# A change to a kernel

A Trainium2 kernel in Tile. Each change is traced through the code before it is run; then its result is given, and at the end why.

## The inputs

From the reference program:

~~~python
D_MODEL = 1024
BATCH = 1
SEQ = 1024
DEPTH = 4
N_MIXERS = 4
EPS = 1e-6
CONV_WIDTH = 1024
CONV_K = 3
FOX_HEADS = 8
FOX_HEAD_DIM = 128
FOX_WIDTH = FOX_HEADS * FOX_HEAD_DIM
Q_BLOCK = 128
GDN_HEADS = 8
GDN_HEAD_DIM = 128
GDN_WIDTH = GDN_HEADS * GDN_HEAD_DIM
GDN_CONV_K = 4
GDN_CHUNK = 64
SWA_HEADS = 16
SWA_KV_HEADS = 4
SWA_GROUP = SWA_HEADS // SWA_KV_HEADS
SWA_HEAD_DIM = 64
SWA_WIDTH = SWA_HEADS * SWA_HEAD_DIM
SWA_KV_WIDTH = SWA_KV_HEADS * SWA_HEAD_DIM
WINDOW = 128
ROPE_THETA = 10000.0
N_CONV_LAYERS = (DEPTH + 3) // 4
N_FOX_LAYERS = (DEPTH + 2) // 4
N_GDN_LAYERS = (DEPTH + 1) // 4
N_SWA_LAYERS = DEPTH // 4
kernel_name = "hybrid_interleaved_mixers"
_drawn_inputs = setup_inputs
def setup_inputs(seed: int = 0) -> dict:
    key = jax.random.key(seed)
    ks = jax.random.split(key, 24)
    f32 = jnp.float32
    D = D_MODEL
    def lin(k, shape):
        return jax.random.normal(k, shape, f32) * (shape[-2] ** -0.5)
    x = jax.random.normal(ks[0], (BATCH, SEQ, D), f32)
    offset = jax.random.randint(ks[1], (BATCH, 1), 0, 1024, dtype=jnp.int32)
    positions = offset + jnp.arange(SEQ, dtype=jnp.int32)[None, :]
    norm_w = 1.0 + 0.1 * jax.random.normal(ks[2], (DEPTH, D), f32)
    final_norm_w = 1.0 + 0.1 * jax.random.normal(ks[3], (D,), f32)
    conv_w_in = lin(ks[4], (N_CONV_LAYERS, D, 4 * CONV_WIDTH))
    conv_w_conv = jax.random.normal(ks[5], (N_CONV_LAYERS, CONV_K, CONV_WIDTH), f32) * (CONV_K ** -0.5)
    conv_w_out = lin(ks[6], (N_CONV_LAYERS, CONV_WIDTH, D))
    fox_w_in = lin(ks[7], (N_FOX_LAYERS, D, 4 * FOX_WIDTH + FOX_HEADS))
    fox_b_f = jax.random.uniform(ks[8], (N_FOX_LAYERS, FOX_HEADS), f32, 1.0, 5.0)
    fox_w_out = lin(ks[9], (N_FOX_LAYERS, FOX_WIDTH, D))
    gdn_w_in = lin(ks[10], (N_GDN_LAYERS, D, 4 * GDN_WIDTH + 2 * GDN_HEADS))
    gdn_w_conv = jax.random.normal(ks[11], (N_GDN_LAYERS, GDN_CONV_K, 3 * GDN_WIDTH), f32) * (GDN_CONV_K ** -0.5)
    gdn_a_log = jnp.log(jax.random.uniform(ks[12], (N_GDN_LAYERS, GDN_HEADS), f32, 1.0, 16.0))
    dt = jnp.exp(jax.random.uniform(ks[13], (N_GDN_LAYERS, GDN_HEADS), f32, math.log(1e-3), math.log(1e-1)))
    gdn_dt_bias = dt + jnp.log(-jnp.expm1(-dt))
    gdn_norm_w = 1.0 + 0.1 * jax.random.normal(ks[14], (N_GDN_LAYERS, GDN_HEAD_DIM), f32)
    gdn_w_out = lin(ks[15], (N_GDN_LAYERS, GDN_WIDTH, D))
    swa_w_in = lin(ks[16], (N_SWA_LAYERS, D, 2 * SWA_WIDTH + 2 * SWA_KV_WIDTH))
    swa_sinks = 0.5 * jax.random.normal(ks[17], (N_SWA_LAYERS, SWA_HEADS), f32)
    swa_w_out = lin(ks[18], (N_SWA_LAYERS, SWA_WIDTH, D))
    return {"x": x, "positions": positions, "norm_w": norm_w, "final_norm_w": final_norm_w,
            "conv_w_in": conv_w_in, "conv_w_conv": conv_w_conv, "conv_w_out": conv_w_out,
            "fox_w_in": fox_w_in, "fox_b_f": fox_b_f, "fox_w_out": fox_w_out,
            "gdn_w_in": gdn_w_in, "gdn_w_conv": gdn_w_conv, "gdn_a_log": gdn_a_log, "gdn_dt_bias": gdn_dt_bias,
            "gdn_norm_w": gdn_norm_w, "gdn_w_out": gdn_w_out,
            "swa_w_in": swa_w_in, "swa_sinks": swa_sinks, "swa_w_out": swa_w_out}
def setup_inputs(seed=0):
    import zlib
    import numpy as np
    out = dict(_drawn_inputs(seed))
    spreads = {}
    factors = {'swa_sinks': 22.402}
    for name, (base, spread) in spreads.items():
        noise = np.random.default_rng([zlib.crc32(name.encode()), seed]).standard_normal(out[name].shape)
        drawn = base * np.exp(spread * noise) if base else spread * noise
        out[name] = __import__('jax').numpy.asarray(drawn.astype(out[name].dtype))
    for name, factor in factors.items():
        out[name] = (out[name] * factor).astype(out[name].dtype)
    return out
~~~

## The kernel

This version passes the check below. Parts that the changes do not touch are left out, as marked.

~~~python
import itertools
import math
from contextlib import ExitStack
import numpy as np
import concourse.bass as bass
import concourse.tile as tile
from concourse import bass_utils, mybir
from concourse.masks import make_identity
from concourse._compat import with_exitstack
F32 = mybir.dt.float32
F32R = mybir.dt.float32r
I32 = mybir.dt.int32
# ... lines 13 to 17 left out
P = 128
D = 1024
S = 1024
NC_ = D // P
NH = 2
HT = S // NH
EPS = 1e-6
WB = 6
NB = 3
# ... lines 27 to 33 left out
class Core:
    def __init__(self, ctx, tc, a):
# ... lines 36 to 40 left out
        self.wp = ec(tc.tile_pool(name="wp", bufs=1))
        self.wk = ec(tc.tile_pool(name="wk", bufs=1))
        self.small = ec(tc.tile_pool(name="small", bufs=2))
# ... lines 44 to 55 left out
        nc.gpsimd.affine_select(out=self.cmask, in_=self.cmask, pattern=[[-1, P]], compare_op=ALU.is_ge,
                                fill=1e30, base=0, channel_multiplier=1)
        self.mhalf = self.const.tile([P, 8], F32, name="mhalf")
        nc.vector.memset(self.mhalf, -0.5)
    def params(self):
# ... lines 61 to 70 left out
        taps = self.tmp("hf", 2)[:96, :P]
# ... lines 72 to 87 left out
    def psum(self, tag, bufs=None):
        n = {"pj": 3, "tr": 2}.get(tag, 1) if bufs is None else bufs
        return self.ps.tile([P, 512], F32, name="ps_" + tag, tag=tag, bufs=n)
    def load_w(self, src, cols=P, eng=None):
        return [self.load_wk(src[j * 512:(j + 1) * 512, :], cols, eng) for j in range(2)]
    def load_wk(self, src, cols, eng=None):
        return self.split_w(self.raw_wk(src, cols), cols, eng)
    def raw_wk(self, src, cols):
        raw = self.wp.tile([P, 4, P], F32, name="wraw", bufs=3)
        self.nc.sync.dma_start(out=raw[:, :, :cols], in_=src.rearrange("(c p) n -> p c n", p=P))
        return raw
    def split_w(self, raw, cols, eng=None):
        nc = self.nc
        hi = self.wp.tile([P, 4, P], F32R, name="whi", bufs=WB)
        lo = self.wp.tile([P, 4, P], F32R, name="wlo", bufs=WB)
        nc.scalar.copy(hi[:, :, :cols], raw[:, :, :cols])
        (eng or nc.gpsimd).tensor_tensor(lo[:, :, :cols], raw[:, :, :cols], hi[:, :, :cols].bitcast(F32), op=ALU.subtract)
        return hi, lo
    def proj(self, w, half, m=P):
        return finish(self.proj_steps(w, half, m))
    def proj_steps(self, w, half, m=P, ps=None, cs=range(NC_)):
        nc = self.nc
        ps = self.psum("pj") if ps is None else ps
        for c in cs:
            hi, lo = w[c // 4]
            hi, lo = hi[:, c % 4, :m], lo[:, c % 4, :m]
# ... lines 114 to 116 left out
            nc.tensor.matmul(ps[:m, :], lo, xhi, start=False, stop=(c == NC_ - 1))
            yield 64
        return ps
    def tmp(self, name, bufs=1):
        return self.wk.tile([P, HT], F32, name=name, tag=name, bufs=bufs)
    def gate2(self, w, c, half):
        finish(self.gate2_steps(w, c, half))
    def gate2_steps(self, w, c, half):
        nc = self.nc
        ps = yield from self.proj_steps(w, half)
        y = self.Y[c][half]
        nc.scalar.activation(y, ps, AF.Tanh, scale=0.5)
        nc.vector.scalar_tensor_tensor(y, y, 1.0, ps, op0=ALU.add, op1=ALU.mult)
    def split_y(self, c, half):
        nc = self.nc
        y = self.Y[c][half]
        nc.scalar.copy(self.hhi[c][half], y)
        nc.vector.tensor_tensor(self.hlo[c][half], y, self.hhi[c][half].bitcast(F32), op=ALU.subtract)
# ... lines 135 to 141 left out
    def rms_rows(self, rs):
        nc = self.nc
        dg = self.tmp("acc").rearrange("p (b k) -> p b k", k=P)
# ... lines 145 to 150 left out
    def norm_half(self, layer, half, rs):
        nc = self.nc
        rb = self.rms_rows(rs)
        for c in range(NC_):
            hf = self.tmp("hf", 2)
            nc.vector.scalar_tensor_tensor(
                hf, self.Y[c][half], self.col("norm_w", layer * NC_ + c), rb, op0=ALU.mult, op1=ALU.mult)
            nc.scalar.copy(self.hhi[c][half], hf)
            eng = nc.gpsimd if c % 2 else nc.vector
            eng.tensor_tensor(self.hlo[c][half], hf, self.hhi[c][half].bitcast(F32), op=ALU.subtract)
    def start(self, layer, wsrc, st):
        nc = self.nc
        x = self.a["x"]
        E = mybir.EngineType
        scratch = itertools.cycle(("t", "cs", "sz"))
        xb, raws = [], []
        for b in range(8):
            xb.append(st.tile([P, D], F32, name="xb", bufs=8))
            n = 2 if b == 3 else 1
            for q in range(n):
                qs = slice(q * D // n, (q + 1) * D // n)
# ... lines 172 to 174 left out
            for i in {3: (0, 1, 2), 7: (3,)}.get(b, ()) if wsrc else ():
                raws.append(self.raw_wk(wsrc[i // 2][i % 2 * 512:(i % 2 + 1) * 512, :], P))
# ... lines 177 to 189 left out
        def arrive(half, c):
# ... lines 191 to 196 left out
            nc.scalar.copy(self.Y[c][half], pts[half][c])
        with self.tc.manual_schedule(engines={E.PE, E.Activation, E.DVE}):
            for half in range(NH):
                ssqs.append(self.small.tile([P, 4, 2], F32, name="ssq"))
            for c, t in enumerate(("sc", "sc", "ov", "pj", "pj", "pj")):
                pts[0][c] = self.psum(t, {"sc": 2}.get(t))
            for b in range(4):
                for q in range(2):
                    stats(0, b, slice(q * 512, (q + 1) * 512), q)
# ... lines 206 to 213 left out
            self.pre = [[self.split_w(raw, P, nc.vector) for raw in raws[:2]]]
            for c in range(1, AHEAD):
                arrive(0, c)
            self.pre.append([self.split_w(raw, P) for raw in raws[2:3]])
            for half in range(NH):
                lows = []
                for c in range(NC_ + 1):
                    if c < NC_:
                        hf = st.tile([P, HT], F32, name=next(scratch), bufs=2)
                        nc.vector.scalar_tensor_tensor(
                            hf, self.Y[c][half], self.col("norm_w", layer * NC_ + c), rb, op0=ALU.mult, op1=ALU.mult)
                        nc.scalar.copy(self.hhi[c][half], hf)
                        arrive(half, c + (2 if half else AHEAD))
                        lows.append((c, hf))
                    if c:
                        e, hf = lows.pop(0)
                        nc.vector.tensor_tensor(self.hlo[e][half], hf, self.hhi[e][half].bitcast(F32), op=ALU.subtract)
                    if half == 0 and c in (1, 2, 3, 4):
                        stats(1, c - 1, slice(0, D), 0)
                    if half == 0 and c == 4:
                        self.pre[1] += [self.split_w(raw, P) for raw in raws[3:]]
# ... lines 235 to 244 left out
    def out_half(self, half, wload, nxt, last):
        nc = self.nc
        acc = self.tmp("acc")
# ... lines 248 to 250 left out
        for fo in range(0 if half else 3):
            w = wload(fo)
            early.append((w, (yield from self.proj_steps(w, half, cs=range(NC_ - 1)))))
        if early:
            yield 0
        for fo in range(NC_):
            xr = self.tmp("xr", 2)
            nc.sync.dma_start(out=xr, in_=self.xd[fo][half])
            if early:
                w, ps = early.pop(0)
                ps = yield from self.proj_steps(w, half, ps=ps, cs=(NC_ - 1,))
            else:
                ps = yield from self.proj_steps(wload(fo), half)
# ... lines 264 to 269 left out
            else:
                sq = self.tmp("hf", 2)
# ... lines 272 to 275 left out
            if last and fo == 4:
                for b in range(4):
                    ots[b] = self.fin.tile([P, D], F32, name="ot", bufs=8)
                    pt = self.out_rows(half, b, 0)
                    if b % 2:
                        nc.scalar.copy(ots[b][:, 0:512], pt)
# ... lines 282 to 310 left out
def layer_conv(k, out):
    nc = k.nc
    w_in = k.a["conv_w_in"][0]
    with k.tc.tile_pool(name="cv", bufs=2) as p:
        k.start(0, [w_in[:, j * 1024:j * 1024 + P] for j in (1, 2)], p)
        for f in range(NC_):
# ... lines 317 to 319 left out
            for n in names:
                c0 = off[n] * 1024 + f * P
                w[n] = k.pre.pop(0) if k.pre else k.load_w(w_in[:, c0:c0 + P])
# ... lines 323 to 325 left out
            def one_c(h):
                ps = k.proj(w["c"], h)
                cs = p.tile([P, HT], F32, name="cs", bufs=2)
                nc.scalar.copy(cs, ps)
# ... lines 330 to 353 left out
            if f == 0:
                t = []
                for h in range(2):
                    t.append(one_v(h, one_c(h)))
# ... lines 358 to 374 left out
def layer_fox(k, out):
    nc = k.nc
    w_in = k.a["fox_w_in"][0]
    sc = 1.0 / math.sqrt(128.0)
    wload = lambda j, hd: k.load_w(w_in[:, j * 1024 + hd * P:j * 1024 + (hd + 1) * P])
    with k.tc.tile_pool(name="fx", bufs=1) as p:
        def keys(w, h):
            ps = yield from k.proj_steps(w, h)
            hi = p.tile([P, HT], F32R, name="khi", bufs=3)
            lo = p.tile([P, HT], F32R, name="klo", bufs=3)
            nc.scalar.copy(hi, ps)
            nc.vector.tensor_tensor(lo, ps, hi.bitcast(F32), op=ALU.subtract)
            return hi, lo
        def queries(w, h):
            ps = yield from k.proj_steps(w, h)
            hi = p.tile([P, HT], F32R, name="qhi", bufs=2)
            lo = p.tile([P, HT], F32R, name="qlo", bufs=2)
            nc.scalar.mul(hi, ps, -sc)
            nc.vector.scalar_tensor_tensor(lo, ps, -sc, hi.bitcast(F32), op0=ALU.mult, op1=ALU.subtract)
            return hi, lo
        def wvalues(hd):
            w = []
            c0 = 2048 + hd * P
            for j in range(4):
                rows = w_in[j * 256:(j + 1) * 256, :].rearrange("(c p) n -> p c n", p=P)
                if hd:
                    raw = k.wp.tile([P, 2, 256], F32, name="wraw", bufs=3)
                    hi = k.wp.tile([P, 2, 256], F32R, name="whi", bufs=WB)
                    lo = k.wp.tile([P, 2, 256], F32R, name="wlo", bufs=WB)
                else:
                    flat = lambda nm, dt, bufs: p.tile([P, 528], dt, name=nm, bufs=bufs).rearrange("p (c n) -> p c n", n=264)
                    raw = p.tile([P, S], F32, name="c_b" if j % 2 else "c_m", bufs=1)[:, :528].rearrange("p (c n) -> p c n", n=264)
                    hi = flat("phi" if j % 2 else "plo", F32R, 2)
                    lo = flat("lg", F32R, 5)
                    nc.sync.dma_start(out=raw[:, :, 256:264], in_=rows[:, :, 4096:4104])
                nc.sync.dma_start(out=raw[:, :, 0:256], in_=rows[:, :, c0:c0 + 256])
                nc.scalar.copy(hi, raw)
                nc.gpsimd.tensor_tensor(lo, raw, hi.bitcast(F32), op=ALU.subtract)
                w.append((hi, lo))
            return w
        def values(w, b, fl):
            n = 256 if fl is None else 264
            ps = k.psum("pj")[:, :n]
            tok = slice((b % 4) * P, (b % 4 + 1) * P)
# ... lines 419 to 425 left out
            lo = p.tile([P, 256], F32R, name="vlo", bufs=10)
            nc.scalar.mul(hi, ps[:, 0:256], 0.5)
            nc.vector.scalar_tensor_tensor(lo, ps[:, 0:256], 0.5, hi.bitcast(F32), op0=ALU.mult, op1=ALU.subtract)
            if fl is not None:
                nc.vector.tensor_copy(fl[:, b, :], ps[:, 256:264])
            return hi, lo
        wk_, wq = wload(1, 0), wload(0, 0)
        ks0 = [(yield from keys(wk_, 0))]
        qs0 = [(yield from queries(wq, 0))]
# ... lines 435 to 441 left out
        nc.gpsimd.affine_select(out=tri, in_=tri, pattern=[[1, P]], compare_op=ALU.is_ge,
                                fill=0.0, base=0, channel_multiplier=-1)
        def gates():
# ... lines 445 to 448 left out
            nc.vector.scalar_tensor_tensor(fl, fl, 0.0, ab, op0=ALU.min, op1=ALU.subtract)
# ... lines 450 to 461 left out
        for hd in range(8):
            if hd == 0:
                ks, qs = ks0, qs0
                wv = wvalues(0)
                ks.append(finish(keys(wk_, 1)))
                qs.append(finish(queries(wq, 1)))
                vs = [values(wv, b, fl) for b in range(8)]
                gates()
            else:
                wk_, wq = wload(1, hd), wload(0, hd)
                ks = [finish(keys(wk_, h)) for h in range(NH)]
# ... lines 473 to 481 left out
            wz = wload(3, hd)
# ... lines 483 to 487 left out
            for j in range(4):
                pq = []
                for i in (2 * j, 2 * j + 1):
                    pq.append(fox_probs(k, p, i, qs, ks, c_b, c_m))
                ov = k.psum("ov")
                qw = 2 * P
                for kk in range(j + 1):
# ... lines 495 to 498 left out
                    for kb in (2 * kk, 2 * kk + 1):
# ... lines 500 to 506 left out
                        offs.append((kb, off, at - off))
                    hi = p.tile([P, 528], F32R, name="phi", bufs=2)
                    lo = p.tile([P, 528], F32R, name="plo", bufs=2)
                    nc.scalar.copy(hi[:, :at], pt[:, :at])
                    nc.vector.tensor_tensor(lo[:, :at], pt[:, :at], hi[:, :at].bitcast(F32), op=ALU.subtract)
                    for kb, off, w in offs:
                        vhi, vlo = vs[kb]
                        ksl = slice((hd % 2) * P, (hd % 2 + 1) * P)
                        o = ov[:, qw - w:qw]
                        nc.tensor.matmul(o, vhi[:, ksl], hi[:, off:off + w], start=(kb == 0), stop=False)
                        nc.tensor.matmul(o, vhi[:, ksl], lo[:, off:off + w], start=False, stop=False)
# ... lines 518 to 522 left out
def fox_probs(k, p, i, qs, ks, c_b, c_m):
    nc = k.nc
    qhi, qlo = qs[i // 4]
    qsl = slice((i % 4) * P, (i % 4 + 1) * P)
# ... lines 527 to 533 left out
    for k0 in range(0, n, HT):
# ... lines 535 to 552 left out
        out.append((lg, w))
    for t, (lg, w) in enumerate(out):
# ... lines 555 to 560 left out
    return [lg for lg, _ in out]
def rope_tables(k, p):
    nc = k.nc
    tabs = [[k.dram.tile([P, HT], F32, name=f"tab{j}_{h}") for h in range(NH)] for j in range(2)]
# ... lines 565 to 592 left out
def layer_swa(k, out):
    nc = k.nc
    w_in = k.a["swa_w_in"][0]
    with k.tc.tile_pool(name="sw", bufs=1) as p:
        tab = [[p.tile([P, HT], F32, name=f"rt{j}_{h}") for h in range(NH)] for j in range(2)]
# ... lines 598 to 605 left out
        nc.gpsimd.affine_select(out=band[:, :P], in_=band[:, :P], pattern=[[1, P]], compare_op=ALU.is_gt,
                                fill=1e30, base=0, channel_multiplier=-1)
        nc.gpsimd.affine_select(out=band[:, P:], in_=band[:, P:], pattern=[[-1, P]], compare_op=ALU.is_ge,
                                fill=1e30, base=0, channel_multiplier=1)
        def rope(w, h, scale):
            ps = yield from k.proj_steps(w, h)
            a = p.tile([P, HT], F32, name="ra", bufs=2)
            if scale == 1.0:
                nc.scalar.copy(a, ps)
# ... lines 615 to 624 left out
        def values(half):
            for b in range(4 * half, 4 * half + 4):
                ps = k.psum("pj")[:, :256]
                tok = slice((b % 4) * P, (b % 4 + 1) * P)
                for c in range(NC_):
                    xhi, xlo = k.hhi[c][half][:, tok], k.hlo[c][half][:, tok]
                    hi, lo = wv[c // 2][0][:, c % 2, :], wv[c // 2][1][:, c % 2, :]
                    nc.tensor.matmul(ps, xhi, hi, start=(c == 0), stop=False)
                    nc.tensor.matmul(ps, xhi, lo, start=False, stop=False)
# ... lines 634 to 636 left out
                nc.vector.scalar_tensor_tensor(vv[b][:, :, 64:128], pv4, 0.5, vv[b][:, :, 0:64].bitcast(F32),
                                               op0=ALU.mult, op1=ALU.subtract)
        def keys(w, h):
            ka[h] = yield from rope(w, h, 1.0)
        def split_keys(m, h):
            a = ka[h]
            kh = [p.tile([P, HT], F32R, name=f"kh{v}_{h}") for v in range(2)]
            kl = p.tile([P, HT], F32R, name=f"kl_{h}")
            for u in range(2):
                src = slice(u * 64, u * 64 + 64)
                for o in range(2):
                    eng = nc.scalar.copy if o else nc.vector.tensor_copy
                    eng(kh[u][o * 64:o * 64 + 64, :], a[src, :])
                nc.vector.tensor_tensor(kl[src, :], a[src, :], kh[u][src, :].bitcast(F32), op=ALU.subtract)
            kk[m, h] = kh, kl
        def queries(w, g, h):
            odd = g // 2 % 2
            a = yield from rope(w, h, -0.125)
            pair = []
            for u in range(2):
                q = p.tile([P, HT], F32R, name="qst", bufs=4)
                src = slice(u * 64, u * 64 + 64)
                hs = slice(odd * 64, odd * 64 + 64)
                ls = slice(64 - odd * 64, 128 - odd * 64)
                nc.scalar.copy(q[hs, :], a[src, :])
                if u == odd:
                    hsrc = q[hs, :]
# ... lines 664 to 667 left out
                nc.vector.tensor_tensor(q[ls, :], a[src, :], hsrc.bitcast(F32), op=ALU.subtract)
                pair.append(q)
            qs[g, h] = pair
        wload = lambda c0: k.load_w(w_in[:, c0:c0 + P])
        ka, kk, qs, wz = {}, {}, {}, {}
        def window(g):
            n = g + 1
            yield from k.gate2_steps(wz[g], g, 1)
            if n == 8:
                return
            yield from queries(wq[n], n, 0)
            if n < 7:
                wq[n + 1] = wload((n + 1) * P)
            yield from queries(wq[n], n, 1)
            if n % 4 == 0:
                wk_ = wload(1024 + n // 4 * P)
                for h in range(NH):
                    yield from keys(wk_, h)
            wz[n] = wload(1536 + n * P)
            yield from k.gate2_steps(wz[n], n, 0)
        wk_ = wload(1024)
        wq = {0: wload(0)}
        for h in range(NH):
            yield from keys(wk_, h)
            split_keys(0, h)
            yield from queries(wq[0], 0, h)
        wv = []
        for j in range(4):
            raw = k.wp.tile([P, 2, 256], F32, name="wraw", bufs=3)
            nc.sync.dma_start(out=raw, in_=w_in[j * 256:(j + 1) * 256, 1280:1536].rearrange("(c p) n -> p c n", p=P))
            hi = k.wp.tile([P, 2, 256], F32R, name="whi", bufs=WB)
            lo = k.wp.tile([P, 2, 256], F32R, name="wlo", bufs=WB)
            nc.scalar.copy(hi, raw)
            nc.gpsimd.tensor_tensor(lo, raw, hi.bitcast(F32), op=ALU.subtract)
            wv.append((hi, lo))
        for h in range(NH):
            values(h)
        wz[0] = wload(1536)
        finish(k.gate2_steps(wz[0], 0, 0))
        wq[1] = wload(P)
        with k.tc.manual_schedule(engines={mybir.EngineType.PE}):
            blks = {}
            def stage(n):
                if n in blks and next(blks[n], None) == "end":
                    del blks[n]
            def slot(fill, units):
                bud[0] += units
                while bud[0] > 0:
                    if fill is out and held[0]:
                        bud[0] = 0
                        return
                    c = next(fill, None)
# ... lines 720 to 724 left out
            for n in range(64 + 4):
                g, i = n // 8, n % 8
                if i == 0 and g < 8:
                    if n:
                        finish(fill)
                    fill, bud[0] = window(g), 0
# ... lines 731 to 735 left out
                for s in range(3):
                    stage(n - (0, 2, 3)[s])
# ... lines 738 to 740 left out
                    if s == 2:
                        stage(n - 4)
# ... lines 743 to 745 left out
                    if g < 7:
                        slot(fill, 2 * 64 if g == 3 else 4 * 64 // 3)
                    elif g == 7:
                        if n * 3 + s < 56 * 3 + 7:
                            k.split_y(n * 3 + s - 56 * 3, 0)
                        if slot(fill, 85):
                            fill = out
# ... lines 753 to 755 left out
def swa_block(k, p, g, i, q, kk, vv, sk, band):
    nc = k.nc
    kv = g // 2
    hs = slice((kv % 2) * 64, (kv % 2) * 64 + 64)
    qsl = slice((i % 4) * P, (i % 4 + 1) * P)
# ... lines 761 to 766 left out
    for kb in kbs:
        if runs and runs[-1][0] == kb // 4:
            runs[-1][2] += P
        else:
            runs.append([kb // 4, (kb % 4) * P, P])
    for u in range(2):
        at = 0
        for h, k0, w in runs:
            kh, kl = kk[g // 4, h]
            nc.tensor.matmul(ps[:, u, at:at + w], q[u][:, qsl], kh[kv % 2][:, k0:k0 + w], start=True, stop=False)
            nc.tensor.matmul(ps[:, u, at:at + w], q[u][hs, qsl], kl[hs, k0:k0 + w], start=False, stop=True)
            at += w
    for u in range(2):
        hd = 2 * g + u
# ... lines 781 to 795 left out
    hi = p.tile([P, HT], F32R, name="phi", bufs=2)
    lo = p.tile([P, HT], F32R, name="plo", bufs=2)
    nc.scalar.copy(hi[:, :2 * n], pt[:, :2 * n])
    nc.vector.tensor_tensor(lo[:, :2 * n], pt[:, :2 * n], hi[:, :2 * n].bitcast(F32), op=ALU.subtract)
    yield
    ov = k.psum("ov")
    for j, kb in enumerate(kbs):
        for x in (hi, lo):
            nc.tensor.matmul(ov[:, :256], vv[kb][:, kv, :], x[:, j * 256:(j + 1) * 256],
                             start=(j == 0 and x is hi), stop=(j == len(kbs) - 1 and x is lo))
    o = p.tile([P, P], F32, name="o", bufs=3)
    nc.scalar.copy(o[0:64, 0:P], ov[64:128, 0:P])
    nc.scalar.copy(o[64:128, 0:P], ov[0:64, P:2 * P])
# ... lines 809 to 814 left out
class Gdn:
    def __init__(self, k, p):
        self.k, self.p = k, p
        nc = self.nc = k.nc
        self.w_in = k.a["gdn_w_in"][0]
        dt = lambda nm: [[k.dram.tile([P, HT], F32, name=f"{nm}{hd}_{h}") for h in range(NH)] for hd in range(8)]
        self.kT_d, self.kd_d, self.E_d = dt("gkT"), dt("gkd"), dt("gE")
        self.LT_d = [[k.dram.tile([4 * 129, P], F32, name=f"gLT{hd}_{h}") for h in range(NH)] for hd in range(8)]
        self.T_d = [[k.dram.tile([P, 32 * 32], F32, name=f"gT{b}_{t}") for t in range(2)] for b in range(2)]
# ... lines 824 to 826 left out
    def gate_setup(self):
        k, p, nc = self.k, self.p, self.nc
        self.wg = k.load_w(self.w_in[:, 4096:4112], 16)
# ... lines 830 to 836 left out
        nc.gpsimd.affine_select(out=self.tri, in_=self.tri, pattern=[[1, P]], compare_op=ALU.is_ge,
                                fill=0.0, base=0, channel_multiplier=-1)
        self.g_d, self.eg_d = (k.dram.tile([8, S], F32, name=n) for n in ("g_d", "eg_d"))
        self.br_d = [[k.dram.tile([1, HT], F32, name=f"gbr{hd}_{h}") for h in range(NH)] for hd in range(8)]
        self.cols = p.tile([P, 4, 8, 8], F32, name="cols")
        self.kg = p.tile([P, 16, 4], F32, name="kg")
        self.egl = p.tile([P, 8, 8], F32, name="egl")
    def gates(self):
        k, p, nc = self.k, self.p, self.nc
        pc, cols = self.pc, self.cols
        lg = []
        for h in range(NH):
            ps = yield from k.proj_steps(self.wg, h, 16)
            lg.append(p.tile([P, HT], F32, name="cv", bufs=2)[0:16])
            nc.scalar.copy(lg[h], ps[0:16, :])
        yield None
        pt = k.psum("tr")
# ... lines 854 to 860 stand in the diff
        beta = cols[:, 0]
        nc.scalar.activation(beta, lt[:, 0:8, :], AF.Tanh, scale=0.5)
        nc.vector.tensor_scalar(beta, beta, 0.5, 0.5, op0=ALU.mult, op1=ALU.add)
        nc.vector.scalar_tensor_tensor(e, x, -1.0, x, op0=ALU.mult, op1=ALU.max)
        nc.scalar.activation(e, e, AF.Exp, scale=-1.0)
        nc.vector.tensor_scalar(wt, e, 1.0, None, op0=ALU.add)
        nc.scalar.activation(q, wt, AF.Ln)
        nc.vector.scalar_tensor_tensor(wt, wt, -1.0, e, op0=ALU.add, op1=ALU.subtract)
        nc.scalar.activation(e, q, AF.Exp, scale=-1.0)
        nc.vector.tensor_tensor(e, e, wt, op=ALU.mult)
        nc.vector.scalar_tensor_tensor(x, x, 0.0, q, op0=ALU.max, op1=ALU.add)
        nc.vector.tensor_tensor(x, x, e, op=ALU.subtract)
# ... lines 873 to 878 left out
        G = tmp[:, 5]
# ... lines 880 to 883 left out
        nc.vector.tensor_tensor(flat(cols[:, 3]), ps[:, 64:128], flat(G), op=ALU.subtract)
# ... lines 885 to 887 left out
        for i, src in enumerate((G, eg)):
            nc.tensor.transpose(ps[0:64, 128 + i * P:128 + (i + 1) * P], flat(src), k.ident)
        for i, dst in enumerate((self.g_d, self.eg_d)):
            row = p.tile([P, P], F32, name="sn", bufs=3)[0:64]
            nc.vector.tensor_copy(row, ps[0:64, 128 + i * P:128 + (i + 1) * P])
            nc.sync.dma_start(out=dst.rearrange("h (b t) -> (h b) t", t=P), in_=row)
        yield None
    def col(self, q, hd, h):
        return self.cols[:, q, hd, h * 4:(h + 1) * 4]
    def colb(self, q, hd, h):
# ... lines 898 to 904 stand in the diff
        cb = p.tile([P, HT + 3], F32, name="cb", bufs=2)
        nc.scalar.copy(cb[:, 3:], ps)
        if h == 0:
            nc.vector.memset(cb[:, 0:3], 0.0)
            self.halo[grp] = p.tile([P, 3], F32, name="halo", bufs=3)
            nc.gpsimd.tensor_copy(self.halo[grp], cb[:, HT:HT + 3])
        else:
            nc.gpsimd.tensor_copy(cb[:, 0:3], self.halo[grp])
        u = p.tile([P, HT], F32, name="cu", bufs=2)
# ... lines 914 to 919 stand in the diff
            self.final = nc.vector.scalar_tensor_tensor(o, o, 1.0, u, op0=ALU.add, op1=ALU.mult)
        else:
            nc.scalar.activation(o, u, AF.Silu)
        return o
    def to_tokens(self, t):
        pt = self.k.psum("tr")
        for c in range(4):
            self.nc.tensor.transpose(pt[:, c * P:(c + 1) * P], t[:, c * P:(c + 1) * P], self.k.ident)
        return pt.rearrange("p (c d) -> p c d", d=P)
    def sumsq(self, pt, name):
        nc, p = self.nc, self.p
        ss = p.tile([P, 4], F32, name=name, bufs=3)
        for c in range(4):
            jk = p.tile([P, P], F32, name="jk", bufs=1)
            nc.scalar.activation(jk, pt[:, c, :], AF.Square, accum_out=ss[:, c:c + 1])
        return ss
    def decay(self, hd, h):
        p, nc = self.p, self.nc
        b4 = lambda t: t.rearrange("p (c d) -> p c d", d=P)
# ... lines 939 to 960 stand in the diff
        nc.gpsimd.tensor_tensor(rk, rk, k.mhalf[:, 0:4], op=ALU.pow)
# ... lines 962 to 984 stand in the diff
            nc.tensor.matmul(pa[:, cs], kr[:, cs], kr[:, cs], start=True, stop=True)
# ... lines 986 to 993 stand in the diff
        if hd % 4 == 0 and h == 0:
            self.U = self.p.tile([P, 32, 32], F32, name="sU", bufs=2)
        at = (hd % 4) * 32 + h * 16
        src = self.LT_d[hd][h]
        diag = bass.AP(tensor=src.tensor, offset=src.offset, ap=[[32 * 129, 16], [P, 32], [1, 32]])
        self.nc.sync.dma_start(out=self.U[at:at + 16], in_=diag)
    def solve(self, b, U):
        p, nc = self.p, self.nc
        T = p.tile([P, 32, 32], F32, name="sT")
# ... lines 1003 to 1005 left out
        for i in range(1, 32):
            step = HT // i
            for n0 in range(0, i, step):
                n1 = min(i, n0 + step)
# ... lines 1010 to 1021 left out
    def advance(self, b, n):
        if b not in self.sol:
            self.sol[b] = self.solve(b, self.U)
        for _ in range(n):
            if next(self.sol[b], 0) == 0:
                break
    def loads(self, hd, h):
        k, p, nc = self.k, self.p, self.nc
        LT = p.tile([P, HT], F32, name="LT", bufs=3)
        nc.sync.dma_start(out=LT.rearrange("p (c i) -> p c i", i=P), in_=self.chunks(self.LT_d[hd][h]))
        TT = p.tile([P, 4, P], F32, name="TT", bufs=NB)
        nc.gpsimd.memset(TT, 0.0)
        T1 = p.tile([P, 4, 64], F32, name="T1", bufs=1)
        nc.gpsimd.memset(T1, 0.0)
        base = (hd % 4) * 32 + h * 16
        for q in range(4):
            qs = slice(32 * q, 32 * q + 32)
            src = [self.T_d[hd // 4][t][base:base + 16, :].rearrange("(c q) (r n) -> q r c n", q=4, n=32)[q] for t in range(2)]
            nc.sync.dma_start(out=TT[qs, :, qs], in_=src[1])
            if q < 3:
                nc.sync.dma_start(out=T1[qs, :, 32:64] if q == 1 else T1[qs, :, 0:32], in_=src[0])
        kT = p.tile([P, HT], F32, name="kT", bufs=NB)
        nc.sync.dma_start(out=kT, in_=self.kT_d[hd][h])
        return LT, TT, T1, kT
    def merge(self, LT, TT, T1):
        k, p, nc = self.k, self.p, self.nc
        LT = LT.rearrange("p (c i) -> p c i", i=P)
        ps = k.psum("pj")
        v32 = lambda a, rows: ps[rows, a:a + 128].rearrange("p (c n) -> p c n", n=32)
        fst = [slice(64 * q, 64 * q + 32) for q in range(2)]
        snd = [slice(64 * q + 32, 64 * q + 64) for q in range(2)]
# ... lines 1053 to 1064 left out
        nc.scalar.copy(T1[snd[0], :, 0:32], v32(128, snd[0]))
        for q in range(2):
            nc.scalar.copy(TT[fst[q], :, snd[q]], v32(128, fst[q]))
        yield 40
        lo, up = slice(0, 64), slice(64, 128)
        v64 = lambda rows: ps[rows, 256:512].rearrange("p (c n) -> p c n", n=64)
        for c in range(4):
            nc.tensor.matmul(v64(up)[:, c, :], LT[lo, c, up], T1[lo, c, :], start=True, stop=True)
# ... lines 1073 to 1075 left out
        for c in range(4):
            nc.tensor.matmul(v64(lo)[:, c, :], Q6[up, c, :], TT[up, c, up], start=True, stop=True)
        nc.scalar.copy(TT[lo, :, up], v64(lo))
        yield 44
    def wload(self, j, hd):
        if hd < 8:
            self.w[j] = self.k.load_w(self.w_in[:, j * 1024 + hd * P:j * 1024 + (hd + 1) * P])
    def prepare(self, hd, h):
        k, p, nc = self.k, self.p, self.nc
        hs = slice(h * HT, (h + 1) * HT)
        LT, TT, T1, kT = self.ahead.pop(0)
        E = p.tile([P, HT], F32, name="LT", bufs=3)
        nc.sync.dma_start(out=E, in_=self.E_d[hd][h])
        eg = p.tile([P, HT], F32, name="LT", bufs=3)
        nc.sync.dma_start(out=eg, in_=self.eg_d[hd:hd + 1, hs].broadcast_to([P, HT]))
        mg = self.merge(LT, TT, T1)
        def mixed(steps, vals, every):
            n = 0
            while True:
                try:
                    yield next(steps)
# ... lines 1097 to 1099 left out
                if n == vals:
                    yield from self.values()
                if every and n % every == 0:
                    yield from itertools.islice(mg, 1)
        first = hd + h == 0
        q = yield from mixed(self.conv_steps(self.w[0], hd, h, "qT", 2), LAG, 0 if first else 2)
        if h:
            self.wload(0, hd + 1)
        if not first:
            yield from mg
        v = yield from mixed(self.conv_steps(self.w[2], 16 + hd, h, "cv", 2), 0, 2)
        yield from mg
        if h:
            self.wload(2, hd + 1)
        nxt = hd * 2 + h + 1
        if nxt < 16:
            self.ahead.append(self.loads(nxt // 2, nxt % 2))
# ... lines 1117 to 1120 left out
        for c in range(4):
            cs = slice(c * P, (c + 1) * P)
            nc.tensor.matmul(pq[:, cs], kT[:, cs], q[:, cs], start=True, stop=True)
            if c % 2:
                yield 43
        QK = p.tile([P, HT], F32, name="QK", bufs=2)
        nc.vector.tensor_tensor(QK, pq, E, op=ALU.mult)
        nc.gpsimd.tensor_tensor(q, q, eg, op=ALU.mult)
        self.vals.append((v, hd, h))
        self.prep[hd, h] = [kT, TT, q, sq, QK]
    def values(self):
        for v, hd, h in self.vals:
            vb = self.p.tile([P, 4, P], F32, name="vb", bufs=2)
            self.nc.vector.tensor_tensor(vb, self.to_tokens(v), self.colb(0, hd, h), op=ALU.mult)
            self.prep[hd, h].append(vb)
            yield 43
        self.vals = []
    def kd_load(self, n):
        if n < 64:
            kd = self.p.tile([P, P], F32, name="kd", bufs=3)
            self.nc.sync.dma_start(out=kd, in_=self.kd_d[n // 8][n // 4 % 2][:, (n % 4) * P:(n % 4 + 1) * P])
            self.kds.append(kd)
    def scan(self, hd, h):
        k, p, nc = self.k, self.p, self.nc
        kT, TT, qd, sq, QK, vb = self.prep.pop((hd, h))
# ... lines 1146 to 1148 left out
        for c in range(4):
            cs = slice(c * P, (c + 1) * P)
            n = h * 4 + c
            self.kd_load(hd * 8 + n + 2)
            kd = self.kds.pop(0)
# ... lines 1154 to 1156 left out
            else:
                nc.tensor.matmul(ps[:, 0:P], kT[:, cs], st, start=True, stop=True)
                r = p.tile([P, P], F32, name="r", bufs=2)
                nc.vector.scalar_tensor_tensor(r, ps[:, 0:P], self.kg[:, hd * 2 + h, c:c + 1], vb[:, c, :],
# ... lines 1161 to 1165 left out
            with k.tc.issue_after(ins.ins):
                self.advance(1, 1)
            yield
            sn = None
            if n < 7:
# ... lines 1171 to 1177 left out
                with k.tc.issue_after(ins.ins):
                    self.advance(1, 1)
            late.append((c, st, vn))
            if c == 0:
                if self.tail:
                    yield from self.tail()
                ov = k.psum("ov")
            else:
                for e, s0, v0 in late:
                    es = slice(e * P, (e + 1) * P)
                    if s0 is not None:
                        nc.tensor.matmul(ov[:, es], qd[:, es], s0, start=True, stop=False)
                    nc.tensor.matmul(ov[:, es], QK[:, es], v0, start=(s0 is None), stop=True)
                for e, _, _ in late:
                    es = slice(e * P, (e + 1) * P)
# ... lines 1193 to 1200 left out
        os_ = p.tile([P, 4, P], F32, name="os", bufs=1)
        nc.vector.tensor_tensor(os_, ov.rearrange("p (c d) -> p c d", d=P), so.unsqueeze(2).broadcast_to([P, 4, P]),
                                op=ALU.mult)
        def tail():
            pt = self.to_tokens(os_.rearrange("p c d -> p (c d)"))
            y = k.Y[hd][h]
            nc.vector.scalar_tensor_tensor(y, pt.rearrange("p c d -> p (c d)"), self.won, y, op0=ALU.mult, op1=ALU.mult)
            if hd == 7:
                k.split_y(7, h)
            yield
        self.tail = tail
FILL = 1300
# ... lines 1213 to 1244 stand in the diff
                take(other, 1)
            take(half, 1)
            take(other, 1)
            gts = g.gates()
# ... lines 1249 to 1297 stand in the diff
            for i in range(16):
                while len(g.prep.get((i // 2, i % 2), ())) < 6:
                    next(fill)
                for j, _ in enumerate(g.scan(i // 2, i % 2)):
                    if i == 14 and j < 7:
                        k.split_y(j, 0)
                    while done < FILL // HOPS:
                        c = next(fill)
                        done += c
# ... lines 1307 to 1309 left out
            for _ in range(3):
                next(out)
# ... lines 1312 to 1315 left out
W_OUT = {0: "conv_w_out", 1: "fox_w_out", 2: "gdn_w_out", 3: "swa_w_out"}
LAYERS = {0: layer_conv, 1: layer_fox, 2: layer_gdn, 3: layer_swa}
@with_exitstack
def hybrid(ctx, tc, layers, *aps):
# ... lines 1320 to 1330 left out
    for i, l in enumerate(layers):
        last = i == len(layers) - 1
        wload = lambda fo, l=l: k.load_w(a[W_OUT[l]][0, :, fo * P:(fo + 1) * P])
        outs.append([k.out_half(half, wload, None if last else layers[i + 1], last) for half in range(NH)])
        body.append(LAYERS[l](k, outs[i][0]))
    for i, (first, second) in enumerate(outs):
        finish(body[i])
        if i == len(layers) - 1:
            k.fin = ctx.enter_context(tc.tile_pool(name="fin", bufs=1))
            body.append(iter(()))
        with tc.manual_schedule(engines={mybir.EngineType.PE}):
            for steps, other in ((first, second), (second, body[i + 1])):
                for c in steps:
                    for _ in range(-c):
                        next(other, None)
# ... lines 1346 to 1355 left out
def kernel(**inputs):
    import concourse.bacc as _bacc
    from concourse.bass_utils import run_bass_kernel_spmd as _run
    nc = _bacc.Bacc("TRN2", target_bir_lowering=False, num_devices=1)
    arrays, args = {}, []
    for name in _INS:
        arr = np.ascontiguousarray(inputs[name])
        arrays[f"in_{name}_dram"] = arr
        args.append(nc.dram_tensor(f"in_{name}_dram", arr.shape, mybir.dt.from_np(arr.dtype), kind="ExternalInput").ap())
    cols = rope_cols()
    arrays["rope_cols_dram"] = cols
    args.append(nc.dram_tensor("rope_cols_dram", cols.shape, F32, kind="ExternalInput").ap())
    for i, (shape, dtype) in enumerate(_OUTS):
        args.append(nc.dram_tensor(f"out_{i}_dram", shape, mybir.dt.from_np(np.dtype(dtype)), kind="ExternalOutput").ap())
# ... lines 1370 to 1373 left out
~~~

## The check

Each version is built for the chip and then run in the instruction-level simulator with its race detector on. The run must end, and the outputs must be finite and agree with the reference within bounds. A version can fail by a data race, a semaphore race, a deadlock, NaN or inf, wrong values, a read of memory that it has not written, or a refusal by the build. The simulator fills memory that was never written with NaN and refuses most reads of bytes that still belong to an earlier tile. Tile gives a tile its slot at its first write; tiles of one tag take their slots in the order in which the code first writes them, while other ready work may be reordered; a deadlock over slots is found when the kernel is built. The race detector takes semaphore waits and drains, with what follows from them, as order. Queue order serves between TensorE's matmuls and transposes, except in the row-tile case below; on another engine it does not order a compute instruction's write after an earlier compute instruction's read, whatever the distance. It also counts as data races, when nothing orders them, two engines on one PSUM bank and 32-partition quadrant, reads included; two matmuls from different row tiles of one tiling mode into one bank and quadrant; and two Pool instructions in which different Q7 cores both read or both write the same 16 partitions, the cores being counted from each operand's start partition. A wait on an engine's compute instruction covers its earlier compute instructions. Most reads of SBUF or PSUM bytes last written under another tensor's name are refused, padding included.

## Change 1, to the kernel above

~~~diff
--- before.py
+++ after.py
@@ -854,7 +854,7 @@
         for b in range(8):
             nc.tensor.transpose(pt[:, b * 16:(b + 1) * 16], lg[b // 4][:, (b % 4) * P:(b % 4 + 1) * P], k.ident[:16, :16])
         lt = pt[:, 0:P].rearrange("p (b a) -> p a b", a=16)
-        tmp = p.tile([P, 8, 8, 8], F32, name="QK", bufs=2)
+        tmp = p.tile([P, 8, 8, 8], F32, name="qT", bufs=2)
         x, e, wt, q, eg = (tmp[:, i] for i in range(5))
         par = lambda i: pc[:, i, :].unsqueeze(2).broadcast_to([P, 8, 8])
         nc.vector.tensor_tensor(x, lt[:, 8:16, :], par(0), op=ALU.add)
@@ -898,7 +898,7 @@
         return self.col(q, hd, h).unsqueeze(2).broadcast_to([P, 4, P])
     def conv(self, w, grp, h, name, bufs):
         return finish(self.conv_steps(w, grp, h, name, bufs))
-    def conv_steps(self, w, grp, h, name, bufs):
+    def conv_steps(self, w, grp, h, name, bufs, cut=False):
         k, p, nc = self.k, self.p, self.nc
         ps = yield from k.proj_steps(w, h)
         tap = lambda j: k.taps[:, j * 24 + grp:j * 24 + grp + 1]
@@ -914,6 +914,8 @@
         nc.scalar.mul(u, ps, tap(3))
         for j, eng in ((2, nc.vector), (1, nc.vector), (0, nc.vector)):
             eng.scalar_tensor_tensor(u, cb[:, j:j + HT], tap(j), u, op0=ALU.mult, op1=ALU.add)
+        if cut:
+            yield None
         o = p.tile([P, HT], F32, name=name, bufs=bufs)
         if 8 <= grp < 16:
             nc.scalar.activation(o, u, AF.Tanh)
@@ -939,22 +941,22 @@
         hs = slice(h * HT, (h + 1) * HT)
         E = p.tile([P, HT], F32, name="TT", bufs=NB)
         nc.sync.dma_start(out=E, in_=self.g_d[hd:hd + 1, hs].broadcast_to([P, HT]))
+        yield
         nc.gpsimd.affine_select(out=b4(E), in_=b4(E), pattern=[[0, 4], [1, P]], compare_op=ALU.is_ge,
                                 fill=-1e30, base=0, channel_multiplier=-1)
         yield
         for c in range(4):
             cs = slice(c * P, (c + 1) * P)
             nc.scalar.activation(E[:, cs], E[:, cs], AF.Exp, bias=self.col(1, hd, h)[:, c:c + 1])
-        self.E.append(E)
+        self.E[hd, h] = E
         yield
     def keys(self, hd, h, w):
         k, p, nc = self.k, self.p, self.nc
         b4 = lambda t: t.rearrange("p (c d) -> p c d", d=P)
-        hs = slice(h * HT, (h + 1) * HT)
-        kr = yield from self.conv_steps(w, 8 + hd, h, "kT", NB)
+        kr = yield from self.conv_steps(w, 8 + hd, h, "kT", NB, cut=True)
+        yield
         nc.sync.dma_start(out=self.kT_d[hd][h], in_=kr)
-        yield None
-        E = self.E.pop(0)
+        yield
         pt = self.to_tokens(kr)
         rk = self.sumsq(pt, "rk")
         nc.vector.tensor_scalar(rk, rk, EPS, None, op0=ALU.add)
@@ -962,23 +964,27 @@
         kq = p.tile([P, 4, 4], F32, name="kq", bufs=3)
         nc.vector.tensor_tensor(kq, self.cols[:, :, hd, h * 4:(h + 1) * 4],
                                 rk.unsqueeze(1).broadcast_to([P, 4, 4]), op=ALU.mult)
-        nc.gpsimd.tensor_copy(self.kg[:, hd * 2 + h, :], kq[:, 2, :])
+        yield
         kd = p.tile([P, 4, P], F32, name="vb", bufs=2)
         for c in range(4):
             nc.scalar.mul(kd[:, c, :], pt[:, c, :], kq[:, 3, c:c + 1])
         nc.sync.dma_start(out=self.kd_d[hd][h], in_=kd)
+        nc.gpsimd.tensor_copy(self.kg[:, hd * 2 + h, :], kq[:, 2, :])
+        E = self.E.pop((hd, h))
         nc.gpsimd.tensor_tensor(b4(E), b4(E), rk.unsqueeze(2).broadcast_to([P, 4, P]), op=ALU.mult)
         nc.sync.dma_start(out=self.E_d[hd][h], in_=E)
-        yield None
+        yield
         pb = k.psum("ov")
         nc.tensor.transpose(pb[0:4, 0:P], kq[:, 0, :], k.ident)
         row = p.tile([P, P], F32, name="sn", bufs=3)[0:4]
         nc.scalar.copy(row, pb[0:4, 0:P])
         nc.sync.dma_start(out=self.br_d[hd][h].rearrange("o (c t) -> (o c) t", t=P), in_=row)
+        yield
         br = p.tile([P, HT], F32, name="qT", bufs=2)
         nc.sync.dma_start(out=br, in_=self.br_d[hd][h].broadcast_to([P, HT]))
+        yield
         nc.gpsimd.tensor_tensor(br, br, E, op=ALU.mult)
-        yield None
+        yield
         pa = k.psum("sc", 2)
         for c in range(4):
             cs = slice(c * P, (c + 1) * P)
@@ -986,8 +992,9 @@
         LT = p.tile([P, HT], F32, name="LT", bufs=3)
         nc.vector.tensor_tensor(LT, pa, br, op=ALU.mult)
         nc.sync.dma_start(out=self.chunks(self.LT_d[hd][h]), in_=LT.rearrange("p (c i) -> p c i", i=P))
+        yield
         self.blocks(hd, h)
-        yield None
+        yield
     def chunks(self, t):
         return bass.AP(tensor=t.tensor, offset=t.offset, ap=[[P, P], [P * 129, 4], [1, P]])
     def blocks(self, hd, h):
@@ -1213,32 +1220,51 @@
 HOPS = 13
 ZF = 5
 LAG = 5
+MAN = {mybir.EngineType.PE, mybir.EngineType.Activation, mybir.EngineType.DVE, mybir.EngineType.Pool, mybir.EngineType.SP}
 def layer_gdn(k, out):
     with k.tc.tile_pool(name="gd", bufs=1) as p:
         g = Gdn(k, p)
-        g.E = []
+        g.E = {}
         g.prep, g.kds, g.ahead, g.w, g.vals, g.tail, g.sol = {}, [], [], {}, [], None, {}
         run = lambda it: [None for _ in it]
         zs = {}
-        def zload(c):
-            if c < 8:
-                g.wload(3, c)
-                zs[c] = g.w[3]
+        none = iter(())
+        def zraw(c, j):
+            raw = p.tile([P, 4, P], F32, name="os")
+            k.nc.sync.dma_start(out=raw, in_=g.w_in[j * 512:(j + 1) * 512, 3 * 1024 + c * P:3 * 1024 + (c + 1) * P]
+                                .rearrange("(c p) n -> p c n", p=P))
+            return raw
+        def zsplit(c, raw):
+            hi = p.tile([P, 4, P], F32R, name="cv", bufs=2)
+            lo = p.tile([P, 4, P], F32R, name="QK", bufs=2)
+            k.nc.scalar.copy(hi, raw)
+            k.nc.gpsimd.tensor_tensor(lo, raw, hi.bitcast(F32), op=ALU.subtract)
+            zs.setdefault(c, []).append((hi, lo))
         def gate(c, h):
-            if h:
-                zload(c + 1)
-            yield from k.gate2_steps(zs[c], c, h)
-        zload(0)
-        zload(1)
+            load = h and c < 7
+            if load:
+                raw = zraw(c + 1, 0)
+            for i, u in enumerate(k.gate2_steps(zs[c], c, h)):
+                yield u
+                if load and i % 4 == 3:
+                    zsplit(c + 1, raw)
+                    if i == 3:
+                        raw = zraw(c + 1, 1)
+        for c in range(2):
+            zs[c] = k.load_w(g.w_in[:, 3 * 1024 + c * P:3 * 1024 + (c + 1) * P])
         yield from gate(0, 0)
         half = gate(1, 0)
         for _ in range(2):
             yield next(half)
         g.gate_setup()
-        with k.tc.manual_schedule(engines={mybir.EngineType.PE}):
-            def take(it, n):
-                for _ in range(n):
-                    next(it, None)
+        E_ = mybir.EngineType
+        def take(it, n=1):
+            for _ in range(n):
+                next(it, None)
+        stages = {}
+        def stage(n, count=1):
+            take(stages.get(n, none), count)
+        with k.tc.manual_schedule(engines={E_.PE}):
             other = k.gate2_steps(zs[0], 0, 1)
             for _ in range(8):
                 take(half, 1)
@@ -1249,49 +1275,66 @@
             take(gts, 17)
             zfill = itertools.chain(gate(1, 1), *(gate(c, h) for c in range(2, 8) for h in range(NH)))
             g.wload(1, 0)
-            stages = {}
-            def stage(n):
-                if n in stages:
-                    take(stages[n], 1)
             fill = itertools.chain(*(g.prepare(i // 2, i % 2) for i in range(16)),
                                    itertools.islice(out, 6), g.values(), out)
-            for n in range(18):
-                if n < 16:
-                    hd, h = n // 2, n % 2
-                    cur = g.keys(hd, h, g.w[1])
-                    if h:
-                        g.wload(1, hd + 1)
-                    stages[n] = cur
-                else:
-                    cur = zfill if n == 16 else fill
-                dec = g.decay(n // 2, n % 2) if n < 16 else iter(())
-                if n:
-                    take(dec, 1)
-                take(cur, 5)
-                if n == 0:
-                    take(gts, 1)
-                if n:
-                    take(dec, 1)
-                stage(n - 1)
-                take(cur, 4 if n < 16 else 3)
-                take(zfill if n < 17 else fill, ZF)
-                if n == 0:
-                    take(zfill, 5)
-                    take(gts, 1)
-                    take(zfill, 3)
-                    take(gts, 1)
-                    take(dec, 2)
-                stage(n - 2)
-                stage(n - 1)
-                if 9 <= n < 15:
-                    g.advance(0, 12)
-                if n == 14:
-                    g.wload(0, 0)
-                if n == 15:
-                    g.wload(2, 0)
-                    g.ahead.append(g.loads(0, 0))
-                    for j in range(2):
-                        g.kd_load(j)
+            stages[0] = g.keys(0, 0, g.w[1])
+            stage(0, 5)
+            take(gts)
+            stage(0, 4)
+            take(zfill, ZF + 5)
+            take(gts)
+            take(zfill, 3)
+            take(gts)
+            stage(0)
+            for _ in g.decay(0, 0):
+                pass
+        def step(n):
+            hd, h = n // 2, n % 2
+            dec = g.decay(hd, h) if n < 16 else none
+            if n < 16:
+                cur = stages[n] = g.keys(hd, h, g.w[1])
+            else:
+                cur = zfill if n == 16 else fill
+            stage(n - 2)
+            stage(n - 3)
+            take(dec)
+            if n < 15 and h:
+                wraw = kraw.pop(0)
+                g.w[1] = [k.split_w(r, P) for r in wraw]
+            if 9 <= n < 15:
+                g.advance(0, 8)
+            take(cur, 5)
+            stage(n - 1)
+            take(dec)
+            stage(n - 1)
+            take(cur, 4 if n < 16 else 3)
+            stage(n - 2)
+            stage(n - 1)
+            if n < 14 and not h:
+                kraw.append([k.raw_wk(g.w_in[j * 512:(j + 1) * 512, 1024 + (hd + 1) * P:1024 + (hd + 2) * P], P) for j in range(2)])
+            take(zfill if n < 17 else fill, ZF)
+            take(dec)
+            if n < 16:
+                take(cur)
+            if 9 <= n < 15:
+                g.advance(0, 4)
+            stage(n - 2)
+            stage(n - 1)
+            if n == 14:
+                g.wload(0, 0)
+            if n == 15:
+                g.wload(2, 0)
+        kraw = [[k.raw_wk(g.w_in[j * 512:(j + 1) * 512, 1024 + P:1024 + 2 * P], P) for j in range(2)]]
+        with k.tc.manual_schedule(engines=MAN):
+            for n in range(1, 16):
+                step(n)
+        with k.tc.manual_schedule(engines={E_.PE}):
+            g.ahead.append(g.loads(0, 0))
+            for j in range(2):
+                g.kd_load(j)
+            step(16)
+            step(17)
+            stage(15)
             take(zfill, 30)
             g.advance(1, 24)
             done = 0
~~~

### Trace

1. Hunks in order.
- `gates`: `tmp` moves from tag "QK" to "qT" (both 2 slots, 2 KiB per partition).
- `conv_steps`: `cut` adds one yield before the output tile.
- `decay`: a yield after the `g_d` DMA; `self.E` becomes a dict keyed by `(hd, h)`.
- `keys`: more yields; the `kg` copy and the `E` pop move later; tags "kT", "vb", "sn", "qT", "LT", PSUM "tr", "ov", "sc"; a yield now precedes `self.blocks(hd, h)`.
- `layer_gdn`: z weights use tags "os" (1 slot), "cv" (2), "QK" (2). Key weights are staged through `kraw` ("wraw", 3). Steps 1 to 15 run under `MAN`, five engines in code order. `advance(0, 12)` is split into 8 and 4. Loads for head 0 move after step 15.

2. The yields of `keys`. `proj_steps` gives 8, one `yield 64` per chunk. Take 9 ends at the `cut` yield and take 10 follows the output tile. Take 11 is the `kT_d` DMA, 12 `rk` and `kq`, 13 `kd`, `E *= rk` and `E_d`, 14 `row` and `br_d`. Take 15 is the `br` load, 16 `br *= E`, 17 `pa`, `LT` and the `LT_d` DMA, 18 `self.blocks`.

3. Takes per step. In its own step, a stage gets 5 + 4 + 1 = 10. In step n, `stage(n - 1)` occurs four times, `stage(n - 2)` three times and `stage(n - 3)` once. The sum is 10 + 4 + 3 + 1 = 18, matching the count above. Stage 0 gets 5 + 4 + 1 = 10 in the preamble. At the end, stage 14 gets its 18th take in step 17, and stage 15 gets it from the final `stage(15)`. So `blocks` for stage m runs at the start of step m + 3.

4. Decay ring "TT", 3 slots. E[n] is first written at step n's first `take(dec)` and last read at take 16, the middle of step n + 2. Only E[n], E[n+1], E[n+2] are live together, and E[n+3] comes afterwards. The pop at take 13, in step n + 1, follows the assignment `self.E[hd, h] = E` in step n. This closes. "kT" runs from take 10 to take 17, also at most three live.

5. Key weights. `cur = stages[n] = g.keys(hd, h, g.w[1])` binds the old weights before `g.w[1]` is replaced. Step 1 pops head 1. Steps 2, 4, ..., 12 append heads 2 to 7, and steps 3, 5, ..., 13 pop them. Stage 2 gets head 1 and stage 14 gets head 7. Two raws are live against three "wraw" slots. "whi" pairs run zs0, zs1, wg, head 0, head 1, and so on over three pairs. Head 1 in step 1 needs a free pair, and zs1 is finished by the 13 preamble takes of `zfill`. This closes.

6. z weights. Could `zsplit(c + 1, raw)` need a slot whose reader comes later? After yield i = 3, chunks 0 to 3 of `zs[c][0]` are emitted, so its slot has no later reader. After i = 7, the same holds for `zs[c][1]`. The second "os" DMA follows the first split. Both `lg` tiles in "cv" are read by transposes in the first `take(gts)`, before the first `zfill` take. `tmp` no longer occupies "QK", and `br` in "qT" appears only in step 2. This closes.

7. End of the phase. Step 17 starts `prepare(0, 0)`, whose E and eg take "LT" slots before stage 15's `LT` does. With the loaded LT, three are held. Is there a cycle? The loaded LT is freed by the merge, which comes from `T_d[0]` and head 0 data, not from stage 15. Only PE order is fixed there, and PE does not wait for stage 15's `LT` multiply unless it needs that "sc" slot, of which there are two. Some PSUM tags of `prepare` are left out; no cycle shows in the printed lines.

8. The solve. `blocks` allocates `self.U` at `hd % 4 == 0 and h == 0` and fills 16 partitions per call: `at = (hd % 4) * 32 + h * 16`. Stage 0 fills 0 to 15, stage 6 fills 96 to 111 and stage 7 fills 112 to 127. Are all eight fills emitted before `solve(0, self.U)` starts?
By step 3, stage m fills at the start of step m + 3. Stage 6 fills at the start of step 9, and stage 7 only at the start of step 10.

9. The first advance. `if 9 <= n < 15: g.advance(0, 8)` stands in step 9 before `take(cur, 5)`. At that point, stage 7 has 10 + 4 + 1 = 15 takes, so even its `LT_d` DMA (take 17) is not emitted. `advance` creates `self.solve(b, self.U)` and pulls up to 8 yields; `g.advance(0, 4)` pulls four more in the same step. At that second call stage 7 has reached take 16: `br *= E`.
In the code before the change, `stage(n - 2)` at n = 9 ran the twelfth and last take of stage 7, with its `blocks`, before `g.advance(0, 12)`. That order is lost.

10. Does the solve read those partitions? `T` is `[P, 32, 32]`, and `solve` takes U whole, 128 partitions with one 32x32 block each. The loop starts at i = 1, with `step = HT // i` = 512, one part per i while i is small. The operand lines of the loop body are left out. The batch is nevertheless solved across all partitions, and the second argument is its only source of L data. Twelve yields from this loop without touching U would leave the loop without its input.
`self.U` for b = 0 has a fresh name in pool "gd", and no printed line clears it. Partitions 112 to 127 are therefore unwritten under this tile when the step 9 instructions read them.

11. Can scheduling repair this? The dependency follows the order of the code: the read is recorded first, and the later DMA becomes a write after a read. Steps 1 to 15 also run in code order on all five engines. The DMA from stage 7 cannot be moved ahead of the read. The bytes are either never written (NaN) or last written under another tensor's name, and both are refused reads.

12. Remaining place: U for b = 1. Stage 8 allocates it at step 11, and `solve` for b = 0 already holds the old one. `advance(1, 24)` follows the final `stage(15)`, which fills the last 16 partitions. This one is in order.

13. Weighing. The slot rings and weight handoffs close on the printed lines. The step 9 advance precedes the stage 7 fill of U by one step, on every schedule, and it is met in the simulator once the build ends. The forecast is a read of unwritten or foreign bytes in partitions 112 to 127 of `sU`. The residual doubt lies in the hidden body of `solve` and in how the simulator labels the NaN.

Verdict before the run: it reads memory that it has not written, or goes out of bounds (chance of passing: 4 in 100).

### Result

The version read memory that it had not written, or went out of bounds.

~~~text
RuntimeError: Attempt to read data for sbuf tensor sU_9973 (id: 1477) accessed memory that's potentially conflicting with
  - vhi_7578 (line 425, id: 1105)
~~~

## Trying a fix

Steps 8 to 10 of the trace found this fault. The tensor `sU_9973` (id 1477) is `self.U` for b = 0, read before stage 7 fills partitions 112 to 127. Those bytes still carry the name `vhi_7578` (line 425, id 1105), from the earlier fox layer.

~~~diff
--- before.py
+++ after.py
@@ -1302,5 +1302,5 @@
                 wraw = kraw.pop(0)
                 g.w[1] = [k.split_w(r, P) for r in wraw]
-            if 9 <= n < 15:
+            if 10 <= n < 16:
                 g.advance(0, 8)
             take(cur, 5)
@@ -1317,5 +1317,5 @@
             if n < 16:
                 take(cur)
-            if 9 <= n < 15:
+            if 10 <= n < 16:
                 g.advance(0, 4)
             stage(n - 2)
~~~

Step 10 runs stage 7's 18th take, with its `blocks`, at `stage(n - 3)` before the first `g.advance(0, 8)`. Six steps of 8 + 4 keep the 72 advances, all before `g.loads(0, 0)`. The generator holds the old U when stage 8 allocates another of the two `sU` slots in step 11. The risk is a left-out tile of `solve` that meets step 15, or a second fault later in the layer, hidden so far. Chance of passing: 80 in 100.

The patched version passed the check.

The run confirms that an advance starting at step 10 passes; the patched version was not run on a chip. It cures the fault: every fill of U for b = 0 now precedes `solve`. Six steps of twelve advances remain, but the solve starts a step later and may reach step 15. Stage 7 has 15 of its 18 takes before step 9's first advance, so three more takes of it there, not one, would be another place (not run). The two hunks were tested only together.

## Why change 1 failed

The check refuses most reads of bytes last written under another tensor's name. Before the change, stage 7's twelfth and last take, with its `blocks`, stood before `g.advance(0, 12)` in step 9, so the writes preceded the read in code order.

A chip would be harmed (not run): the early reads of head 3's second half would take leftover bytes as coefficients, and the DMA that fills them would come only after those reads.

The trace in hindsight. The forecast was right, and by the true cause. Steps 3, 8 and 9 decided it, and their counts hold on recounting. Step 10 inferred that `solve` reads U across all partitions, since the loop's operand lines are left out; the refused `sU` read, and the pass once the advances start at step 10, bear that out. Step 11 left open NaN or foreign bytes; the result settles it as foreign bytes. Step 7 left a possible slot cycle open through unprinted PSUM tags; the patched version keeps that code and builds.

To carry over. When extra yields stretch a generator over more steps of a software pipeline, recount in which step its last write is emitted, and compare that with every fixed step number, such as `9 <= n`, that starts a consumer of what that write fills.
